# A change to a kernel

A Trainium2 kernel in raw Bass. Each change is traced through the code before it is run; then its result is given, and at the end why.

## The inputs

From the reference program:

~~~python
D_MODEL = 2048
BATCH = 1
SEQ = 256
DEPTH = 1
CHUNK = 64
Q_BLOCK = 128
MIX_WIDTH = D_MODEL
EPS = 1e-6
MLA_HEADS = 8
MLA_Q_LORA = 512
MLA_KV_LORA = 256
MLA_NOPE = 128
MLA_ROPE = 64
MLA_V = 128
ROPE_BASE = 10000.0
SB_HEADS = 8
SB_DIM = 64
FOX_HEADS = 8
FOX_DIM = 64
IN_SIZES = (MLA_Q_LORA, MLA_KV_LORA, MLA_ROPE, 3 * SB_HEADS * SB_DIM, 3 * FOX_HEADS * FOX_DIM, FOX_HEADS)
IN_WIDTH = MLA_Q_LORA + MLA_KV_LORA + MLA_ROPE + 3 * SB_HEADS * SB_DIM + 3 * FOX_HEADS * FOX_DIM + FOX_HEADS
OUT_SIZES = (MLA_HEADS * MLA_V, SB_HEADS * SB_DIM, FOX_HEADS * FOX_DIM)
D_FF = 4 * D_MODEL
kernel_name = 'hybrid_mla_stickbreak_fox_block'
_drawn_inputs = setup_inputs
def setup_inputs(seed: int = 0) -> dict:
    key = jax.random.key(seed)
    ks = jax.random.split(key, 20)
    n = jax.random.normal
    f32 = jnp.float32
    L, D = DEPTH, D_MODEL
    return {
        'x': n(ks[0], (BATCH, SEQ, D), f32),
        'c': n(ks[1], (BATCH, D), f32),
        'w_ada': n(ks[2], (L, D, 6 * D), f32) * (0.5 * D ** -0.5),
        'b_ada': n(ks[3], (L, 6 * D), f32) * 0.01,
        'norm_mix': 1.0 + 0.02 * n(ks[4], (L, D), f32),
        'w_in': n(ks[5], (L, D, IN_WIDTH), f32) * D ** -0.5,
        'q_norm': 1.0 + 0.02 * n(ks[6], (L, MLA_Q_LORA), f32),
        'w_uq': n(ks[7], (L, MLA_Q_LORA, MLA_HEADS * (MLA_NOPE + MLA_ROPE)), f32) * MLA_Q_LORA ** -0.5,
        'kv_norm': 1.0 + 0.02 * n(ks[8], (L, MLA_KV_LORA), f32),
        'w_ukv': n(ks[9], (L, MLA_KV_LORA, MLA_HEADS * (MLA_NOPE + MLA_V)), f32) * MLA_KV_LORA ** -0.5,
        'b_forget': 0.1 * n(ks[10], (L, FOX_HEADS), f32),
        'out_norm': 1.0 + 0.02 * n(ks[11], (L, MIX_WIDTH), f32),
        'w_out': n(ks[12], (L, MIX_WIDTH, D), f32) * MIX_WIDTH ** -0.5,
        'norm_ffn': 1.0 + 0.02 * n(ks[13], (L, D), f32),
        'w_ff1': n(ks[14], (L, D, D_FF), f32) * D ** -0.5,
        'w_ff2': n(ks[15], (L, D_FF, D), f32) * D_FF ** -0.5,
        'final_norm': 1.0 + 0.02 * n(ks[16], (D,), f32),
    }
def setup_inputs(seed=0):
    import zlib
    import numpy as np
    out = dict(_drawn_inputs(seed))
    spreads = {}
    factors = {'b_ada': 2.997,
     'norm_mix': 8.0,
     'q_norm': 8.0,
     'kv_norm': 8.0,
     'b_forget': 8.0,
     'out_norm': 21.845,
     'norm_ffn': 16.76,
     'final_norm': 24.563}
    for name, (base, spread) in spreads.items():
        noise = np.random.default_rng([zlib.crc32(name.encode()), seed]).standard_normal(out[name].shape)
        drawn = base * np.exp(spread * noise) if base else spread * noise
        out[name] = __import__('jax').numpy.asarray(drawn.astype(out[name].dtype))
    for name, factor in factors.items():
        out[name] = (out[name] * factor).astype(out[name].dtype)
    return out
~~~

## The kernel

This version passes the check below. Parts that the changes do not touch are left out, as marked.

~~~python
from contextlib import ExitStack
import numpy as np
import concourse.bass as bass
from concourse import mybir
P = 128
D, S, FF = 2048, 256, 8192
EPS = 1e-6
KT = D // P
H, QL, KVL, NOPE, ROPE, VD = 8, 512, 256, 128, 64, 128
DH = 64
CHUNK, ROPE_BASE = 64, 10000.0
MASKED = -1e30
BW = 512
UK = 2
UC = UK * BW
RING = 4
LOADS = 7
LAG = RING
U_IN = 8 * (KT // UK)
# ... lines 20 to 30 left out
ADA = 4
SH_A, SC_A, G_A, SH_M, SC_M, G_M = range(6)
PARTS = (1, 1, 2, 2, 2)
# ... lines 34 to 63 stand in the diff
USE_OUT = 42
USE_FFN = 46
# ... lines 66 to 70 left out
C_END = C_ID + P
K_ROT, K_COS, K_SIN, K_TRI, K_NEG, K_SEL, K_BF = np.cumsum([0, P, S, S, P, P, H]).tolist()
K_END = K_BF + 4 * P // 2
# ... lines 74 to 76 left out
AT_SB, AT_FX, AT_ML = 0, H, 2 * H
# ... lines 78 to 83 left out
def ada_at(t):
    if t < H:
        return range(A_X + 7 * t // 2, A_X + 7 * (t + 1) // 2)
    at = lambda i: A_X + 28 + 20 * min(15, i) // 15
    return range(at(t - H), at(t - H + 1))
def ada_out(j):
# ... lines 90 to 96 stand in the diff
            return at.enter_context(nc.sbuf_tensor(name, shape, dt))
        def sem(name):
            return ctx.enter_context(nc.semaphore(name))
        raw = sb("raw", [P, LOADS, UK, BW])
# ... lines 101 to 103 left out
        ada = sb("ada", [P, ADA, D // 2])
        c_rep = sb("c_rep", [P, D])
        tmp = sb("tmp", [P, 4, S])
        tmp2 = sb("tmp2", [P, 4, S])
        cols = sb("cols", [P, C_END])
        mod = sb("mod", [P, 6, KT])
# ... lines 110 to 112 left out
        half_sum = sb("half_sum", [P, 2])
        part_sum = sb("part_sum", [P, 6 * KT])
        rstd = sb("rstd", [P, 2, S])
        small = sb("small", [P, KT])
        row = sb("row", [P, 2, HEADS])
# ... lines 118 to 130 left out
        with ExitStack() as r:
            pT = sb("pT", [P, 8, S], F32, r)
# ... lines 133 to 135 left out
            v_sb = sb("v_sb", [P, 2, BW], F32, r)
            v_fx = sb("v_fx", [P, 2, BW], F32, r)
            consts = sb("consts", [P, K_END + 56], F32, r)
            with ExitStack() as v:
                xn = sb("xn", [P, KT, S], F32, v)
# ... lines 141 to 154 stand in the diff
        ident = cols[:, C_ID:C_ID + P]
        y0 = el[:, :, 0:S]
        fx, fl = tmp2[0:H, 3, :], tmp2[0:H, 2, :]
        packed = consts[:, K_BF:K_END].bitcast(BF16)
# ... lines 159 to 161 left out
        probs = [scratch(tmp)[:, i * 384:i * 384 + 384] for i in range(2)]
        ps = [ctx.enter_context(nc.psum_tensor(f"ps{i}", [P, 4, 512], F32)) for i in range(2)]
# ... lines 164 to 170 stand in the diff
        psum_ready = sem("psum_ready")
        psum_free = sem("psum_free")
        ada_done = sem("ada_done")
        silu_step = sem("silu_step")
        c_spread, c_kept = sem("c_spread"), sem("c_kept")
# ... lines 176 to 209 left out
        c_back = sem("c_back")
        result_ready = sem("result_ready")
# ... lines 212 to 218 stand in the diff
        def set_of(use):
            return quarters(split(use))
        latents = ps[0][:, 0:2, :]
        def in_use(p, b):
# ... lines 223 to 229 stand in the diff
            if b < 2:
                return pT[:, 4 * b:4 * b + 4, :]
            at = 4 * (b - 2) - (4 if b > V_BLOCKS[0] else 0)
            return qk[:, at:at + 4, :]
        def part_psum(b, use):
            return split(use) if b in V_BLOCKS else set_of(use)
        def ada_in_part(p, b):
# ... lines 237 to 253 stand in the diff
            return ps[0][:, 1, :] if pair < 4 else ps[0][:, pair % 2, :]
        @block.sync
        def _(sp):
            def load_unit(u):
                slot = u % LOADS
                if u >= LOADS:
                    sp.wait_ge(*lo_ready(u - LOADS))
# ... lines 261 to 298 stand in the diff
                    ahead += 1
                for _ in LAT_OF[t] if t < len(LAT_OF) else ():
                    load_unit(u)
                    u += 1
            load_unit(u)
# ... lines 304 to 314 left out
            for j in range(4):
                sp.wait_ge(result_ready, 4 * j + 4)
                src = (tmp, tmp2, sq, ssq)[j]
                sp.dma_start(out[:, 4 * j * S:(4 * j + 4) * S], scratch(src)).then_inc(ld_out, 16)
            sp.wait_ge(ld_out, 64)
        @block.scalar
        def _(sc):
            def hi(u):
                sc.wait_ge(raw_full[u % LOADS], 16 * (u // LOADS + 1))
# ... lines 324 to 336 left out
            def rough(n, halves=1):
                sc.wait_ge(mean_done, n)
                sc.activation(y0[:, 0:halves, :], rstd[:, 0:halves, :], ACT.Ln).then_inc(ln_step, 1)
                sc.wait_ge(ln_step, n)
                sc.activation(y0[:, 0:halves, :], y0[:, 0:halves, :], ACT.Exp, scale=-0.5).then_inc(root_done, 1)
            def mix_operand(j):
                sc.wait_ge(gain_ready, j + 1)
                sc.wait_ge(*((xn_first, j + 1) if j < 2 else (xn_rest, j // 2)))
                if j >= 2:
                    sc.wait_ge(op_lo, j - 1)
                else:
                    sc.wait_ge(psum_ready, READY_XS)
                for k in range(2):
                    ins = sc.activation(tmp[:, 2 * (j % 2) + k, :], xn[:, 2 * j + k, :], ACT.Identity,
                                        bias=mod[:, SH_A, 2 * j + k:2 * j + k + 1],
                                        scale=gain[:, 2 * j + k:2 * j + k + 1])
                ins.then_inc(t_done, 1)
                sc.wait_ge(t_done, j + 1)
                sc.activation(hT[:, 2 * j:2 * j + 2, 0, :], tmp[:, 2 * (j % 2):2 * (j % 2) + 2, :],
                              ACT.Copy).then_inc(op_hi, 1)
            def operand_hi(n, dst, bias):
                sc.wait_ge(t_ready, scaled(n) + 1)
                t = tmp[:, 2 * (n % 2):2 * (n % 2) + 2, :]
                if bias is None:
                    sc.activation(dst[:, :, 0, :], t, ACT.Copy).then_inc(op_hi, 1)
                else:
                    sc.activation(dst[:, 0, 0, :], t[:, 0, :], ACT.Identity, bias=bias[:, 0:1])
                    sc.activation(dst[:, 1, 0, :], t[:, 1, :], ACT.Identity, bias=bias[:, 1:2]).then_inc(op_hi, 1)
            sc.preload_act_table_set("natural_log_exp_and_others")
            sc.wait_ge(ld_cols, 16)
            sc.activation(c_act[:, :], cols[:, C_C:C_C + KT], ACT.Exp, scale=-1.0).then_inc(silu_step, 1)
# ... lines 368 to 375 stand in the diff
            u = RING
            for p, n in enumerate(PARTS):
                for b in range(BLOCKS):
                    for _ in range(n):
                        hi(u)
                        u += 1
                    if p == 0:
                        sc.wait_ge(unit_used, b + 1)
# ... lines 384 to 397 stand in the diff
                    elif b == 4:
                        sc.wait_ge(forget_step, 1)
                        sc.activation(fl, fx, ACT.Abs).then_inc(forget_step, 1)
                        sc.wait_ge(forget_step, 2)
                        sc.activation(fl, fl, ACT.Exp, scale=-1.0).then_inc(forget_step, 1)
                        sc.wait_ge(forget_step, 3)
# ... lines 404 to 411 stand in the diff
                        operand_hi(R_CQ + 2, lat[:, 4:6, :, :], None)
                    elif b == 7:
                        sc.wait_ge(part_done, 8 * p + 6)
                        sc.activation(qk[:, 8:12, :], qk[:, 8:12, :], ACT.Copy, scale=DH ** -0.5).then_inc(q_scaled, 1)
            dests = [q_nope[:, 0:4, :], q_nope[:, 4:8, :], rope_raw[:, :, :], k_nope[:, 0:4, :],
                     k_nope[:, 4:8, :], v_mla[:, :, 0:BW], v_mla[:, :, BW:2 * BW]]
            def read_latent(n):
                sc.wait_ge(unit_used, B_LAT + LAT_OF[n][-1] + 1)
                src = latents if n >= 5 else quarters(latents)
                sc.activation(dests[n], src, ACT.Copy, scale=(NOPE + ROPE) ** -0.5 if n < 3 else 1.0)\
                    .then_inc(latent_read, 1)
            def soft_parts(i):
# ... lines 424 to 431 left out
                sc.activation(e, e, ACT.Ln, bias=cols[:, C_ONE:C_ONE + 1]).then_inc(ln_done, 1)
            def stick_probs(i):
# ... lines 434 to 436 left out
                sc.activation(pt[:, i % 2, :], z_bank(i)[:, 0:3 * P], ACT.Exp).then_inc(stick_ready, 1)
            def soft_probs(j):
                p, at, s = probs[j % 2], soft_place(j), score_bank(j)
# ... lines 440 to 446 left out
                sc.activation(p[:, P:3 * P], s[:, P:3 * P], ACT.Exp, bias=mx[:, j, 1:2],
                              accum_out=row[:, 1, at:at + 1]).then_inc(probs_ready, 1)
# ... lines 449 to 466 left out
            def out_hi(pair):
                sc.wait_ge(out_turned, pair + 1)
                for k in range(2):
                    kt = (2 * pair + k + 8) % KT
# ... lines 471 to 474 left out
            for t in range(STEPS):
# ... lines 476 to 484 left out
                if t == 3:
                    sc.wait_ge(forget_step, 6)
                    sc.activation(foxG[32:32 + H, :], foxA[0:H, :], ACT.Copy, scale=-1.0).then_inc(neg_f_ready, 1)
# ... lines 488 to 507 left out
            out_hi(3)
            hi(B_OUT + LAG + 2)
# ... lines 510 to 517 stand in the diff
            out_hi(5)
            out_hi(6)
# ... lines 520 to 527 left out
            for j in range(8):
                if j == 0:
                    sc.wait_ge(ada_done, A_GM)
                operand_hi(R_FFN + j, hT[:, 2 * j:2 * j + 2, :, :], mod[:, SH_M, 2 * j:2 * j + 2])
            for half in range(2):
                base = B_FF + half * (U_FF1 + U_FF2)
                use1 = (USE_FF1A, USE_FF1B)[half]
                for it in range(4):
                    for b in range(2):
# ... lines 537 to 542 left out
                        sc.activation(act[:, 4 * b + 8 * it:4 * b + 8 * it + 4, 0, :], tmp2[:, :, :],
                                      ACT.Copy).then_inc(act_hi, 1)
# ... lines 545 to 561 left out
        def _(gp):
# ... lines 563 to 565 left out
            def lo(u):
                slot = u % RING
# ... lines 568 to 614 left out
            for n, at in enumerate((AT_SB, AT_FX)):
                gp.wait_ge(head_scaled, n + 1)
                for q in range(2):
                    o = o_tok[:, q, H * VD + n * BW:H * VD + (n + 1) * BW].rearrange("p (h d) -> p h d", d=DH)
                    gp.tensor_tensor(o, o, hss[:, q, at:at + H].unsqueeze(2).to_broadcast([P, H, DH]),
                                     ALU.mult).then_inc(normed, 1)
            for j in range(U_OUT - LAG):
                lo(B_OUT + LAG + j)
                if j == 8:
                    gp.memset(ssq[:, :, :], 0.0).then_inc(zeroed, 1)
# ... lines 625 to 628 left out
            gp.memset(ssq[:, :, :], 0.0).then_inc(zeroed, 1)
# ... lines 630 to 633 left out
        def _(ve):
            def lo(u):
                slot = u % RING
                ve.wait_ge(hi_done, u + 1)
                ve.tensor_tensor(w_lo[:, slot, :, :], raw[:, u % LOADS, :, :], w_hi[:, slot, :, :].bitcast(F32),
                                 ALU.subtract).then_inc(lo_vec, 1)
# ... lines 640 to 660 stand in the diff
                                        ALU.mult, ALU.add)
            def invert(n, halves=1):
                y, t, r = y0[:, 0:halves, :], tmp2[:, 0:halves, :], rstd[:, 0:halves, :]
                ve.wait_ge(root_done, n)
                ve.scalar_tensor_tensor(out=t, in0=y, scalar=-0.5, in1=y, op0=ALU.mult,
                                        op1=ALU.mult).then_inc(newton, 1)
                ve.wait_ge(newton, 2 * n - 3)
                ve.tensor_tensor(t, t, r, ALU.mult).then_inc(newton, 1)
                ve.wait_ge(newton, 2 * n - 2)
                ve.scalar_tensor_tensor(out=r, in0=t, scalar=1.5, in1=y, op0=ALU.add,
                                        op1=ALU.mult).then_inc(rstd_ready, 1)
                ve.wait_ge(rstd_ready, n)
            def make_gain(g, c, k0, n, last):
                ve.wait_ge(ada_done, last + 1)
                ve.tensor_tensor(gain[:, k0:k0 + n], mod[:, g, k0:k0 + n], cols[:, c + k0:c + k0 + n],
                                 ALU.mult).then_inc(gain_ready, 1)
# ... lines 677 to 700 left out
            def add_block(p, b):
                use, dst = in_use(p, b), part_dest(b)
# ... lines 703 to 705 left out
                ve.wait_ge(unit_used, 8 * PART_AT[p] + PARTS[p] * (b + 1))
                ve.tensor_tensor(dst, dst, part_psum(b, use), ALU.add).then_inc(part_done, 1)
                ve.wait_ge(part_done, 8 * p + b + 1)
                ve.sem_inc(psum_free, 1)
            def gate_block(use, used, step, blocks, blk, g, it):
                ve.wait_ge(unit_used, used + step * it)
                for n in range(4):
                    x = xT[:, blk + n, :]
                    ins = ve.scalar_tensor_tensor(out=x, in0=set_of(use)[:, n, :], scalar=mod[:, g, blk + n:blk + n + 1],
                                                  in1=x, op0=ALU.mult, op1=ALU.add).then_inc(x_new, 1)
# ... lines 716 to 719 left out
            for n, g in enumerate((SC_A, SC_M)):
                ve.tensor_scalar(plus_one[:, n * KT:(n + 1) * KT], cols[:, C_B + KT * g:C_B + KT * g + KT], 1.0, None,
                                 ALU.add).then_inc(one_added, 1)
            ve.wait_ge(silu_step, 1)
            den = small[:, 0:KT]
            ve.tensor_scalar(den, c_act[:, :], 1.0, None, ALU.add).then_inc(silu_step, 1)
            ve.wait_ge(silu_step, 2)
            ve.reciprocal(den, den).then_inc(silu_step, 1)
            ve.wait_ge(silu_step, 3)
# ... lines 729 to 735 stand in the diff
                ins.then_inc(gain_ready, 1)
            def mix_lo(j):
# ... lines 738 to 740 left out
            def latent_means():
# ... lines 742 to 748 left out
                ve.wait_ge(ld_const, 16)
                ve.tensor_tensor(sp[:, 0, 0:S], pT[:, T_KR, :], consts[:, K_COS:K_COS + S], ALU.mult).then_inc(kr_term, 1)
                ve.wait_ge(kr_turned, 1)
                ve.tensor_tensor(sp[:, 1, 0:S], banks[:, 1, 0:S], consts[:, K_SIN:K_SIN + S],
                                 ALU.mult).then_inc(kr_term, 1)
                ve.wait_ge(kr_term, 2)
                ve.sem_inc(psum_free, 1)
                ve.tensor_tensor(pT[:, T_KR, :], sp[:, 0, 0:S], sp[:, 1, 0:S], ALU.add).then_inc(rope_done, 1)
# ... lines 757 to 771 stand in the diff
            ve.wait_ge(rstd_ready, 1)
            for p, n in enumerate(PARTS):
                last = p + 1 == len(PARTS)
                for b in range(BLOCKS):
                    todo = list(ada_in_part(p, b))
# ... lines 777 to 787 left out
                    for a in todo[:1]:
                        ada_tile(a)
                    if not last:
                        if p == 0 and b == 6:
                            mix_lo(1)
                        if p and b == 4:
# ... lines 794 to 807 stand in the diff
                    if last and b == 3:
                        ve.tensor_scalar(fx, pT[0:H, T_F, :], cols[0:H, C_BF:C_BF + 1], None,
# ... lines 810 to 815 stand in the diff
                                        cols[:, C_QN + 2 * m:C_QN + 2 * m + 2], 0)
                    if p:
# ... lines 818 to 822 left out
            def softplus(i):
# ... lines 824 to 826 left out
                ve.scalar_tensor_tensor(out=sp[:, i % 2, :], in0=z_bank(i)[:, 0:3 * P], scalar=0.0,
                                        in1=el[:, i % 2, :], op0=ALU.max, op1=ALU.add).then_inc(softplus_done, 1)
            def soft_max(j):
                s = score_bank(j)
                ve.wait_ge(scores_done, H + j + 1)
# ... lines 832 to 838 stand in the diff
                                        (22, group_bank(4), 4 * VD, 2), (24, group_bank(5), 6 * VD, 2))[n]
                ve.wait_ge(out_ready, ready)
                ve.tensor_copy(o_tok[:, :, c:c + 2 * P].rearrange("p q (h d) -> p h q d", h=heads),
                               src.rearrange("p (h q d) -> p h q d", h=heads, q=2))\
                    .then_inc(out_read, 1)
            def sum_outputs(n):
                at, heads = ((AT_SB, 8), (AT_FX, 8), (AT_ML, 4), (AT_ML + 4, 4))[n]
                ve.wait_ge(out_squared, n + 1)
                ve.tensor_reduce(hss[:, :, at:at + heads],
                                 scratch(tmp2).rearrange("p (q h d) -> p q h d", q=2, h=heads), AX.X,
                                 ALU.add).then_inc(out_summed, 1)
            def head_mean(n, at, count, feats):
                h, r, t = hss[:, :, at:at + count], row[:, :, at:at + count], ht[:, :, at:at + count]
                ve.scalar_tensor_tensor(out=t, in0=r, scalar=EPS, in1=r, op0=ALU.mult,
                                        op1=ALU.mult).then_inc(head_step, 1)
                ve.wait_ge(head_step, n)
                return ve.scalar_tensor_tensor(out=h, in0=h, scalar=1.0 / feats, in1=t, op0=ALU.mult, op1=ALU.add)
            def head_newton(n, at, count):
                h, y, t = hss[:, :, at:at + count], hy[:, :, at:at + count], ht[:, :, at:at + count]
                ve.wait_ge(head_ln, (n // 4) * 2 + 2)
                ve.scalar_tensor_tensor(out=t, in0=y, scalar=-0.5, in1=y, op0=ALU.mult,
                                        op1=ALU.mult).then_inc(head_step, 1)
                ve.wait_ge(head_step, n + 1)
                ve.tensor_tensor(t, t, h, ALU.mult).then_inc(head_step, 1)
                ve.wait_ge(head_step, n + 2)
                ve.scalar_tensor_tensor(out=h, in0=t, scalar=1.5, in1=y, op0=ALU.add,
                                        op1=ALU.mult).then_inc(head_scaled, 1)
            def out_lo(pair):
                ve.wait_ge(op_hi, R_O + pair + 1)
                for k in range(2):
                    kt = (2 * pair + k + 8) % KT
# ... lines 870 to 932 left out
            ve.wait_ge(c_back, 1)
# ... lines 934 to 946 left out
            mean(USE_FFN, 1, 0, D).then_inc(mean_done, 1)
# ... lines 948 to 955 left out
            for half in range(2):
                base = B_FF + half * (U_FF1 + U_FF2)
                use1 = (USE_FF1A, USE_FF1B)[half]
                for it in range(8):
# ... lines 960 to 966 stand in the diff
                    ve.wait_ge(relu_done, n)
                    if n > 1:
                        ve.wait_ge(act_lo, n - 1)
                    ve.scalar_tensor_tensor(out=tmp2[:, :, :], in0=set_of(use1 + it), scalar=0.0, in1=tmp[:, :, :],
                                            op0=ALU.max, op1=ALU.mult).then_inc(relu2, 1)
# ... lines 972 to 978 left out
                if half == 0:
                    ve.wait_ge(ada_done, A_END)
# ... lines 981 to 1001 left out
        def _(pe):
# ... lines 1003 to 1005 left out
            def unit(u, banks, rhs, kt0, ready, first, last):
                slot, low = u % RING, w_lo[:, u % RING, :, :]
# ... lines 1008 to 1023 left out
            def turned_unit(u, acc, lhs, kt0, ready, first, last):
                slot, low = u % RING, w_lo[:, u % RING, :, :]
                pe.wait_ge(*ready)
# ... lines 1027 to 1043 left out
            def residual_sums(use, bank, added, squares):
                s = ps[use % 2][:, bank, 0:S]
                pe.wait_ge(ssq_done, added)
                for k in range(4):
                    pe.matmul(s, ones, ssq[:, k, :], start=(k == 0), stop=False)
                for k in range(4):
                    pe.wait_ge(sq_done, squares + k + 1)
                    ins = pe.matmul(s, ones, sq[:, k, :], start=False, stop=(k == 3))
# ... lines 1052 to 1058 stand in the diff
            pe.wait_ge(silu_step, 4)
            for h in range(2):
                for k in range(8):
                    ins = pe.matmul(crep_ps[h][:, k * P:(k + 1) * P],
                                    c_act[:, 8 * h + k:8 * h + k + 1].to_broadcast([P, P]), ident,
                                    start=True, stop=True)
                ins.then_inc(c_spread, 1)
            for k in range(KT):
                if k % 4 == 0:
# ... lines 1068 to 1074 stand in the diff
                    product(8 * PART_AT[p] + n * b, n, in_use(p, b), hT, 2 * PART_AT[p],
                            lambda j: (op_lo, PART_AT[p] + j + 1), turned=b in V_BLOCKS)
                    if p + 1 == len(PARTS) and b == 3:
# ... lines 1078 to 1089 left out
                        pe.wait_ge(ld_const, 16)
                        pe.matmul(banks[:, 1, 0:S], consts[:, K_ROT:K_ROT + P], pT[:, T_KR, :], start=True,
                                  stop=True).then_inc(kr_turned, 1)
            def latent(n):
                if n:
                    pe.wait_ge(latent_read, n)
                else:
                    pe.wait_ge(psum_free, USE_OUT)
# ... lines 1098 to 1108 left out
            def stick_scores(i):
# ... lines 1110 to 1113 left out
                if i == 0:
                    pe.wait_ge(q_scaled, 1)
                    pe.wait_ge(psum_free, USE_OUT + 1)
                if i == 2:
                    pe.wait_ge(ada_done, A_X)
# ... lines 1119 to 1131 left out
            def weigh(o, p, v, d):
                pe.matmul(o[:, 0:d], p[:, 0:P], v[:, 0, :], start=True, stop=True)
                pe.matmul(o[:, d:2 * d], p[:, P:2 * P], v[:, 0, :], start=True, stop=False)
                return pe.matmul(o[:, d:2 * d], p[:, 2 * P:3 * P], v[:, 1, :], start=False, stop=True)
            def stick_weigh(i):
                pe.wait_ge(stick_ready, i + 1)
# ... lines 1138 to 1144 stand in the diff
                n, tile, r = j % H, j % H // 2, DH * (j % 2)
                if j < 2:
                    pe.wait_ge(stick_ready, H - 1 + j)
                    pe.wait_ge(q_scaled, 2)
                elif j == 2:
# ... lines 1150 to 1172 left out
            def soft_weigh(j):
                g, n, d = out_group(j), j % H, DH if j < H else VD
                v = v_fx if j < H else v_mla
                first = j % (4 if j < H else 2) == 0
                at = 0 if first else j % (4 if j < H else 2) * 2 * d
# ... lines 1178 to 1182 left out
            def out_turn(pair):
# ... lines 1184 to 1190 left out
                for k in range(2):
                    kt = (2 * pair + k + 8) % KT
# ... lines 1193 to 1249 left out
def shape_constants():
    c = np.zeros((P, K_END), np.float32)
    m = np.arange(P)
    low = m % ROPE < ROPE // 2
    c[m[low] + ROPE // 2, K_ROT + m[low]] = -1.0
    c[m[~low] - ROPE // 2, K_ROT + m[~low]] = 1.0
    inv = np.float32(ROPE_BASE) ** (-np.arange(0, ROPE, 2, dtype=np.float32) / np.float32(ROPE))
    ang = np.arange(S, dtype=np.float32)[None, :] * inv[m % (ROPE // 2)][:, None]
    c[:, K_COS:K_COS + S] = np.cos(ang)
    c[:, K_SIN:K_SIN + S] = np.sin(ang)
    q, k = m[:, None], m[None, :]
    c[:, K_TRI:K_TRI + P] = np.where(q >= k, -1.0, 0.0)
    c[:, K_NEG:K_NEG + P] = -1.0
    small = [np.eye(P)] + [np.where(allowed, 0.0, MASKED)
                           for allowed in (q < k, k <= q, k < (q // CHUNK + 1) * CHUNK)]
    halves = (np.concatenate(small, axis=1).astype(np.float32).view(np.uint32) >> 16).astype(np.uint16)
    c[:, K_BF:K_END] = np.ascontiguousarray(halves).view(np.float32)
    for n in range(H):
        c[[n, 32 + n], K_SEL + n] = 1.0
    return c
# ... lines 1270 to 1272 left out
def kernel(x, c, w_ada, b_ada, norm_mix, w_in, q_norm, w_uq, kv_norm, w_ukv, b_forget,
# ... lines 1274 to 1286 left out
    parts += [
        uq[:, :, :NOPE].reshape(QL, -1), uq[:, :, NOPE:].reshape(QL, -1),
        ukv[:, :, :NOPE].reshape(KVL, -1), ukv[:, :, NOPE:].reshape(KVL, -1), np.roll(a(w_out)[0], -H * VD, axis=0)]
    before_out = len(parts) - 1
    for h in range(2):
        parts += [w_ff1[:, h * FF // 2:(h + 1) * FF // 2], w_ff2[h * FF // 2:(h + 1) * FF // 2]]
    parts = [units_of(w) for w in parts]
# ... lines 1294 to 1300 stand in the diff
        v = feature_columns(v)
        cols[:, at:at + v.shape[1]] = v
    cols[:, C_C:C_C + D // P] = feature_columns(a(c)[0])
    cols[:H, C_BF] = a(b_forget)[0]
# ... lines 1305 to 1311 stand in the diff
    y = nc.dram_tensor("y", (P, KT * S), F32, kind="ExternalOutput").ap()
    hybrid_block(nc, *aps, y)
    r = run_bass_kernel_spmd(nc, [{f"in_{n}": v for n, v in arrays.items()}], core_ids=[0])
    got = r.results[0]["y"]
    return np.ascontiguousarray(got.reshape(P, KT, S).transpose(2, 1, 0).reshape(1, S, D))
~~~

## The check

Each version is built for the chip and then run in the instruction-level simulator with its race detector on. The run must end, and the outputs must be finite and agree with the reference within bounds. A version can fail by a data race, a semaphore race, a deadlock, NaN or inf, wrong values, a read of memory that it has not written, or a refusal by the build. The simulator fills memory that was never written with NaN and refuses most reads of bytes that still belong to an earlier tile. The race detector takes semaphore waits and drains, with what follows from them, as order. Queue order serves between TensorE's matmuls and transposes, except in the row-tile case below; on another engine it does not order a compute instruction's write after an earlier compute instruction's read, whatever the distance. It also counts as data races, when nothing orders them, two engines on one PSUM bank and 32-partition quadrant, reads included; two matmuls from different row tiles of one tiling mode into one bank and quadrant; and two Pool instructions in which different Q7 cores both read or both write the same 16 partitions, the cores being counted from each operand's start partition. A wait on an engine's compute instruction covers its earlier compute instructions. Most reads of SBUF or PSUM bytes last written under another tensor's name are refused, padding included.

## Change 1, to the kernel above

~~~diff
--- before.py
+++ after.py
@@ -34,30 +34,33 @@
 PART_AT = (0, 1, 2, 4, 6, 8)
 BLOCKS = 8
 V_BLOCKS = (4, 7)
-A_GA, A_SHM, A_SCM, A_GM, A_END = 64, 96, 128, 160, 192
+A_GA, A_SHM, A_SCM, A_GM, A_END = 32, 64, 96, 128, 160
+WHOLE = 4
 A_EARLY = 18
 A_X, A_OUT = A_GA + A_EARLY, A_GA + A_EARLY + 48
-WIDE = 7
-A_WIDE = A_GA - A_GA % WIDE
 def ada_of(a):
-    if A_GA <= a < A_GM:
-        m, half = (a - A_GA, 1) if a < A_X else (a - A_X, 0) if a < A_OUT else (a - A_OUT + A_EARLY, 1)
+    if a < A_GA:
+        return (SC_A, SH_A)[a % 2], a // 2, None
+    if a < A_GM:
+        m, half = (a - A_GA, 0) if a < A_X else (a - A_X, 1) if a < A_OUT else (a - A_OUT + A_EARLY, 0)
         return (G_A, SH_M, SC_M)[m // KT], m % KT, half
     pair, side, half = a // 4, a % 2, a % 4 // 2
-    if a < A_GA:
-        return (SC_A, SH_A)[side], pair, half
     return G_M, pair % 8 * 2 + side, half
 def ada_part(a):
     return a - A_GA if a < A_X else a - A_X if a < A_OUT else a - A_OUT + A_EARLY
 def ada_slot(a):
-    return a % WIDE if a < A_WIDE else (a - A_WIDE) % ADA
+    return a % WHOLE if a < A_GA else (a - A_GA) % ADA
 def ada_round(a):
-    return a // WIDE + 1 if a < A_WIDE else A_WIDE // WIDE + (a - A_WIDE) // ADA + 1
+    return a // WHOLE + 1 if a < A_GA else (a - A_GA) // ADA + 1
 def ada_before(a):
-    return a - WIDE if a < A_WIDE + ADA else a - ADA
-ADA_STOPS = ((8, 9, 10, 12, 14, 16, 17, 18, 19), (19, 21, 23, 25, 27, 29, 31, 32, 32),
-             (32, 35, 38, 41, 44, 46, 48, 48, 48), (48, 51, 54, 57, 60, 62, 64, 64, 64),
-             (64, 67, 70, 73, 75, 77, 78, 80, 82))
+    return a - WHOLE if a < A_GA else A_GA - WHOLE + (a - A_GA) // 2 if a < A_GA + ADA else a - ADA
+ADA_STOPS = ((4, 4, 5, 6, 7, 8, 8, 9, 10), (10, 11, 12, 12, 13, 14, 15, 16, 16),
+             (16, 17, 18, 20, 21, 22, 24, 24, 24), (24, 25, 26, 28, 29, 30, 32, 32, 32),
+             (32, 35, 38, 41, 43, 44, 46, 48, 50))
+def ada_ahead(u):
+    if u < 6:
+        return 3 + u
+    return min(8 + (8 * (u - 6) + 12) // 13, 16 + max(0, u - 18) // 2) if u < 51 else 32 + 3 * (u - 51) // 2
 USE_XS = 0
 USE_IN = 1
 USE_LST = 37
@@ -90,7 +93,7 @@
     at = lambda i: A_OUT + (A_GM - A_OUT) * min(25, max(0, i - 4)) // 25
     return range(at(j), at(j + 1))
 T_CQ, T_CKV, T_KR, T_F = 0, 4, 6, 7
-def hybrid_block(nc, xt_in, cols_in, consts_in, w_ada, weights, out):
+def hybrid_block(nc, xt_in, cols_in, consts_in, w_whole, w_ada, weights, out):
     ctx = ExitStack()
     with ctx:
         def sb(name, shape, dt=F32, at=ctx):
@@ -141,14 +144,16 @@
             o_tok = sb("o_tok", [P, 2, D], F32, r)
             with ExitStack() as v:
                 lat = sb("lat", [P, 6, 2, S], F32R, v)
+                pt = sb("pt", [P, 2, 3 * P], F32, v)
             with ExitStack() as v:
-                ada_more = sb("ada_more", [P, WIDE - ADA, D // 2], F32, v)
-                pt = sb("pt", [P, 2, 3 * P], F32, v)
+                ada_more = sb("ada_more", [P, 4, D // 2], F32, v)
                 el = sb("el", [P, 2, 3 * P], F32, v)
                 sp = sb("sp", [P, 2, 3 * P], F32, v)
         act = sb("act", [P, HALF, 2, S], F32R)
-        ssq = sb("ssq", [P, 4, S])
-        sq = sb("sq", [P, 4, S])
+        with ExitStack() as v:
+            sb("gap", [P, S], F32, v)
+            ssq = sb("ssq", [P, 4, S], F32, v)
+            sq = sb("sq", [P, 4, S], F32, v)
         squares = (tmp, tmp2, sq, qk[:, 0:4, :])
         rope_raw = tmp
         ones = cols[:, C_ONE:C_ONE + P]
@@ -164,7 +169,8 @@
         ld_cols, ld_const, ld_out = sem("ld_cols"), sem("ld_const"), sem("ld_out")
         ld_x = [sem(f"ld_x{i}") for i in range(4)]
         raw_full = [sem(f"raw_full{i}") for i in range(LOADS)]
-        ada_full = [sem(f"ada_full{i}") for i in range(WIDE)]
+        whole_full = [sem(f"whole_full{i}") for i in range(WHOLE)]
+        ada_full = [sem(f"ada_full{i}") for i in range(ADA)]
         hi_done = sem("hi_done")
         lo_pool, lo_vec = sem("lo_pool"), sem("lo_vec")
         unit_used = sem("unit_used")
@@ -212,7 +218,9 @@
         block = ctx.enter_context(nc.Block())
         def split(use):
             if USE_OUT <= use < USE_FFN:
-                return (ps[0][:, 2:4, :], ps[1][:, 0:2, :])[(use - USE_OUT) % 2]
+                return (ps[1][:, 2:4, :], ps[0][:, 2:4, :])[(use - USE_OUT) % 2]
+            if use < USE_OUT:
+                return ps[0][:, 2 * (use % 2):2 * (use % 2) + 2, :]
             return ps[use % 2][:, 0:2, :]
         def quarters(banks):
             return banks.rearrange("p b (h t) -> p (b h) t", h=2)
@@ -223,7 +231,8 @@
             return USE_IN + 8 * p + b + (1 if USE_IN + 8 * p + b >= USE_LST else 0)
         def lo_ready(u):
             return (lo_pool, u + 1) if u < B_FF else (lo_vec, u - B_FF + 1)
-        crep_ps = [ps[h][:, 2:4, :].rearrange("p b n -> p (b n)") for h in range(2)]
+        crep_all = ps[1][:, :, :].rearrange("p b n -> p (b n)")
+        crep_ps = [crep_all[:, h * D // 2:(h + 1) * D // 2] for h in range(2)]
         def part_dest(b):
             if b in V_BLOCKS:
                 return v_sb[:, :, :] if b == V_BLOCKS[0] else v_fx[:, :, :]
@@ -237,17 +246,21 @@
             return range(ADA_STOPS[p][b], ADA_STOPS[p][b + 1])
         def ada_room(a):
             slot = ada_slot(a)
-            return ada[:, slot, :] if slot < ADA else ada_more[:, slot - ADA, :]
+            if a >= A_GA:
+                return ada[:, slot, :]
+            return (ada if slot < 2 else ada_more)[:, slot % 2 * 2:slot % 2 * 2 + 2, :].rearrange("p s n -> p (s n)")
+        def ada_landed(a):
+            return (whole_full if a < A_GA else ada_full)[ada_slot(a)]
         def scaled(n):
             return n - 16 if n >= R_FFN else n - 8
         def z_bank(i):
-            return ps[1][:, i % 3, :]
+            return (ps[0][:, 2, :], ps[0][:, 3, :], ps[1][:, 0, :])[i % 3]
         def score_bank(j):
-            return (ps[1][:, 0, :], ps[1][:, 1, :], ps[0][:, 0, :])[j % 3]
+            return (ps[0][:, 2, :], ps[0][:, 3, :], ps[0][:, 0, :])[j % 3]
         def out_group(j):
             return j // 4 if j < H else 2 + (j - H) // 2
         def group_bank(g):
-            return ps[1][:, 2 + g % 2, :]
+            return ps[1][:, g % 2, :]
         def soft_place(j):
             return AT_FX + j
         def late_bank(pair):
@@ -261,38 +274,24 @@
                 sp.dma_start(raw[:, slot, :, :].rearrange("p k n -> p (k n)"),
                              weights[u, :, :]).then_inc(raw_full[slot], 16)
             def load_ada(a):
-                if a >= WIDE:
+                if a >= WHOLE:
                     sp.wait_ge(ada_done, ada_before(a) + 1)
-                sp.dma_start(ada_room(a), w_ada[a, :, :]).then_inc(ada_full[ada_slot(a)], 16)
+                sp.dma_start(ada_room(a), w_whole[a, :, :] if a < A_GA else w_ada[a - A_GA, :, :])\
+                    .then_inc(ada_landed(a), 16)
             sp.dma_start(cols[:, :], cols_in).then_inc(ld_cols, 16)
             load_ada(0)
             for b in range(4):
                 sp.dma_start(xT[:, 4 * b:4 * b + 4, :].rearrange("p k t -> p (k t)"),
                              xt_in[:, 4 * b * S:(4 * b + 4) * S]).then_inc(ld_x[b], 16)
-            for a in range(1, 7):
-                load_ada(a)
-            u, ahead = 0, 7
-            for _ in range(LOADS + 1):
-                load_unit(u)
-                u += 1
-                if ahead < WIDE + 5:
+            ahead = 1
+            for u in range(U_IN + LOADS + 1):
+                if u == 48:
+                    sp.dma_start(consts[:, 0:K_END], consts_in).then_inc(ld_const, 16)
+                while ahead < min(ada_ahead(u), A_X + ADA - 1):
                     load_ada(ahead)
                     ahead += 1
-            for p, n in enumerate(PARTS):
-                if p + 2 == len(PARTS):
-                    sp.dma_start(consts[:, 0:K_END], consts_in).then_inc(ld_const, 16)
-                for b in range(BLOCKS):
-                    stop = ada_in_part(p, b).stop
-                    room = stop + (WIDE if stop + WIDE <= A_WIDE else ADA) - 1
-                    for _ in range(n):
-                        if ahead < room:
-                            load_ada(ahead)
-                            ahead += 1
-                        load_unit(u)
-                        u += 1
-                    while ahead < room:
-                        load_ada(ahead)
-                        ahead += 1
+                load_unit(u)
+            u = U_IN + LOADS + 1
             for t in range(STEPS):
                 while ahead < ada_at(t).stop + ADA:
                     load_ada(ahead)
@@ -368,8 +367,8 @@
             for b in range(4):
                 sc.wait_ge(ld_x[b], 16)
                 sc.activation(squares[b][:, :, :], xT[:, 4 * b:4 * b + 4, :], ACT.Square).then_inc(sq_done, 1)
+            rough(1)
             hi(0)
-            rough(1)
             mix_operand(0)
             for u in range(1, RING):
                 hi(u)
@@ -384,14 +383,15 @@
                         sc.activation(part_dest(b), part_psum(b, in_use(0, b)), ACT.Copy).then_inc(part_done, 1)
                         sc.wait_ge(part_done, b + 1)
                         sc.sem_inc(psum_free, 1)
-                        if b == 5:
-                            mix_operand(1)
-                    elif p + 1 < len(PARTS):
-                        if b == 4:
-                            mix_operand(PART_AT[p + 1])
-                        if b == (6 if n == 1 else 7):
-                            mix_operand(PART_AT[p + 2] - 1)
-                    elif b == 3:
+                    if p == 0 and b == 5:
+                        mix_operand(1)
+                    if 1 <= p < len(PARTS) - 1 and b == 4:
+                        mix_operand(PART_AT[p + 1])
+                    if 1 <= p < len(PARTS) - 1 and b == (6 if n == 1 else 7):
+                        mix_operand(PART_AT[p + 2] - 1)
+                    if p + 1 < len(PARTS):
+                        pass
+                    elif b == 2:
                         sc.wait_ge(part_done, 8 * p + 2)
                         sc.activation(sq[:, :, :], pT[:, T_CQ:T_CQ + 4, :], ACT.Square).then_inc(sq_done, 1)
                         sc.activation(tmp2[:, 0:2, :], pT[:, T_CKV:T_CKV + 2, :], ACT.Square).then_inc(sq_done, 1)
@@ -404,8 +404,8 @@
                         sc.activation(fl, fl, ACT.Ln, bias=cols[0:H, C_ONE:C_ONE + 1]).then_inc(forget_step, 1)
                         sc.wait_ge(part_done, 8 * p + 3)
                         sc.activation(qk[:, 0:4, :], qk[:, 0:4, :], ACT.Copy, scale=DH ** -0.5).then_inc(q_scaled, 1)
+                        rough(2, halves=2)
                     elif b == 5:
-                        rough(2, halves=2)
                         operand_hi(R_CQ, lat[:, 0:2, :, :], None)
                         operand_hi(R_CQ + 1, lat[:, 2:4, :, :], None)
                     elif b == 6:
@@ -510,8 +510,8 @@
             square_outputs(3)
             hi(B_OUT + LAG + 3)
             head_rough(2, AT_ML, H)
-            sc.wait_ge(c_kept, 2)
-            sc.activation(crep_ps[1], c_rep[:, D // 2:D], ACT.Copy).then_inc(c_back, 1)
+            sc.wait_ge(c_kept, 1)
+            sc.activation(crep_ps[0], c_rep[:, 0:D // 2], ACT.Copy).then_inc(c_back, 1)
             for j in range(4, 7):
                 hi(B_OUT + LAG + j)
             out_hi(4)
@@ -640,21 +640,23 @@
             def ada_tile(a):
                 room = ada_room(a)
                 g, kt, half = ada_of(a)
-                if A_GA <= a < A_GM:
+                if a < A_GA:
+                    first, last, part, c = True, True, None, crep_all
+                elif a < A_GM:
                     m = ada_part(a)
-                    second = a >= A_OUT or A_X <= a < A_X + A_EARLY
-                    part, c = part_sum[:, m:m + 1], crep_ps[half]
+                    last = a >= A_OUT or A_X <= a < A_X + A_EARLY
+                    first, part, c = not last, part_sum[:, m:m + 1], crep_ps[half]
                 else:
-                    second = half == 1
-                    part, c = half_sum[:, a % 2:a % 2 + 1], crep_ps[half] if a < A_GA else c_rep[:, half * D // 2:(half + 1) * D // 2]
+                    first, last = half == 0, half == 1
+                    part, c = half_sum[:, a % 2:a % 2 + 1], c_rep[:, half * D // 2:(half + 1) * D // 2]
                 bias = cols[:, C_B + KT * g + kt:C_B + KT * g + kt + 1] if g not in (SC_A, SC_M) else \
                     plus_one[:, kt:kt + 1] if g == SC_A else plus_one[:, KT + kt:KT + kt + 1]
-                ve.wait_ge(ada_full[ada_slot(a)], 16 * ada_round(a))
+                ve.wait_ge(ada_landed(a), 16 * ada_round(a))
                 if a >= 2:
                     ve.wait_ge(ada_done, a - 1)
                 ve.tensor_tensor_reduce(out=room, in0=room, scale=1.0,
-                                        scalar=part if second else bias, in1=c, op0=ALU.mult, op1=ALU.add,
-                                        accum_out=mod[:, g, kt:kt + 1] if second else part
+                                        scalar=bias if first else part, in1=c, op0=ALU.mult, op1=ALU.add,
+                                        accum_out=mod[:, g, kt:kt + 1] if last else part
                                         ).then_inc(ada_done, 1)
             def mean(use, bank, half, width):
                 return ve.tensor_scalar(rstd[:, half, :], ps[use % 2][:, bank, 0:S], 1.0 / width, EPS,
@@ -729,7 +731,7 @@
             ve.tensor_tensor(c_act[:, :], cols[:, C_C:C_C + KT], den, ALU.mult).then_inc(silu_step, 1)
             ve.wait_ge(one_added, 2)
             def mix_gain(j):
-                ve.wait_ge(ada_done, 8 * j + 8)
+                ve.wait_ge(ada_done, 4 * j + 4)
                 for k in range(2 * j, 2 * j + 2):
                     ins = ve.tensor_scalar(gain[:, k:k + 1], mod[:, SC_A, k:k + 1],
                                            cols[:, C_MIX + k:C_MIX + k + 1], None, ALU.mult)
@@ -757,15 +759,14 @@
             def normed_tiles(b):
                 ve.tensor_tensor(xn[:, 4 * b:4 * b + 4, :], xT[:, 4 * b:4 * b + 4, :],
                                  rstd[:, 0, :].unsqueeze(1).to_broadcast([P, 4, S]), ALU.mult).then_inc(xn_rest, 1)
-            ve.wait_ge(c_spread, 1)
+            ve.wait_ge(c_spread, 2)
             ada_tile(0)
-            ada_tile(1)
+            ve.tensor_copy(c_rep[:, :], crep_all).then_inc(c_kept, 1)
             ve.wait_ge(psum_ready, READY_XS)
             mean(USE_XS, 0, 0, D).then_inc(mean_done, 1)
             ve.wait_ge(mean_done, 1)
             ve.sem_inc(psum_free, 1)
-            ve.wait_ge(c_spread, 2)
-            for a in range(2, 8):
+            for a in range(1, 4):
                 ada_tile(a)
             mix_gain(0)
             mix_lo(0)
@@ -794,14 +795,11 @@
                             mix_lo(PART_AT[p + 1])
                         if p and b == 7:
                             mix_lo(PART_AT[p + 2] - 1)
-                    if p == 2 and b >= 6:
-                        h = b - 6
-                        ve.tensor_copy(c_rep[:, h * D // 2:(h + 1) * D // 2], crep_ps[h]).then_inc(c_kept, 1)
-                    if last and b == 5:
+                    if last and b == 6:
                         operand_lo(R_CQ, lat[:, 0:2, :, :], None)
                         operand_lo(R_CQ + 1, lat[:, 2:4, :, :], None)
                         scaled_pair(R_CQ + 2, pT[:, T_CKV:T_CKV + 2, :], cols[:, C_KVN:C_KVN + 2], 1)
-                    if last and b == 6:
+                    if last and b == 7:
                         operand_lo(R_CQ + 2, lat[:, 4:6, :, :], None)
                     for a in todo[1:]:
                         ada_tile(a)
@@ -810,6 +808,7 @@
                                          ALU.add).then_inc(forget_step, 1)
                     if last and b == 4:
                         latent_means()
+                    if last and b == 5:
                         invert(2, halves=2)
                         for m in range(2):
                             scaled_pair(R_CQ + m, pT[:, T_CQ + 2 * m:T_CQ + 2 * m + 2, :],
@@ -832,7 +831,7 @@
                 ve.tensor_reduce(mx[:, j, 0:1], s[:, 0:P], AX.X, ALU.max, negate=True).then_inc(max_done, 1)
                 ve.tensor_reduce(mx[:, j, 1:2], s[:, P:3 * P], AX.X, ALU.max, negate=True).then_inc(max_done, 1)
             def read_group(n):
-                ready, src, c, heads = ((4, ps[1][:, 3, :], H * VD, 4), (8, ps[1][:, 3, :], H * VD + 4 * DH, 4),
+                ready, src, c, heads = ((4, ps[1][:, 1, :], H * VD, 4), (8, ps[1][:, 1, :], H * VD + 4 * DH, 4),
                                         (12, group_bank(0), H * VD + H * DH, 4),
                                         (16, group_bank(1), H * VD + H * DH + 4 * DH, 4),
                                         (18, group_bank(2), 0, 2), (20, group_bank(3), 2 * VD, 2),
@@ -960,7 +959,7 @@
                     for j in range(8):
                         lo(base + LAG + 8 * it + j)
                         if half == 0 and j == 1 and it == 0:
-                            ve.wait_ge(c_kept, 2)
+                            ve.wait_ge(c_kept, 1)
                         if half == 0 and j % 2 == 1:
                             ada_tile(A_GM + 4 * it + j // 2)
                     n = 8 * half + it + 1
@@ -1052,7 +1051,7 @@
                 ins.then_inc(psum_ready, 1)
             def keep_warm(n):
                 for _ in range(n):
-                    pe.matmul(ps[1][:, 0, 0:S], pT[:, 0, 0:P], pT[:, 0, :], start=True, stop=True)
+                    pe.matmul(ps[0][:, 3, 0:S], pT[:, 0, 0:P], pT[:, 0, :], start=True, stop=True)
             pe.wait_ge(warm_ready, 1)
             keep_warm(4)
             pe.wait_ge(ld_cols, 16)
@@ -1068,7 +1067,7 @@
                     pe.wait_ge(sq_done, k // 4 + 1)
                 ins = pe.matmul(ps[0][:, 0, 0:S], ones, squares[k // 4][:, k % 4, :], start=(k == 0), stop=(k == KT - 1))
             ins.then_inc(psum_ready, 1)
-            pe.wait_ge(ada_done, 6)
+            pe.wait_ge(ada_done, 3)
             keep_warm(5)
             for p, n in enumerate(PARTS):
                 for b in range(BLOCKS):
@@ -1138,7 +1137,7 @@
                 if i == 4:
                     pe.wait_ge(out_read, 1)
                 at = i % 4 * 2 * DH
-                weigh(ps[1][:, 3, at:at + 2 * DH], pt[:, i % 2, :], v_sb[:, :, i * DH:(i + 1) * DH],
+                weigh(ps[1][:, 1, at:at + 2 * DH], pt[:, i % 2, :], v_sb[:, :, i * DH:(i + 1) * DH],
                       DH).then_inc(out_ready, 1)
             def soft_scores(j):
                 s = score_bank(j)
@@ -1294,7 +1293,9 @@
     parts[before_out] = parts[before_out][[8 * b + k for b, k in zip(OUT_BLOCK, OUT_K)]]
     weights = np.concatenate(parts)
     ada = a(w_ada)[0].T.reshape(6, KT, P, D)
-    ada = np.stack([ada[g, kt, :, half * (D // 2):(half + 1) * (D // 2)] for g, kt, half in map(ada_of, range(A_END))])
+    whole = np.stack([ada[g, kt] for g, kt, _ in map(ada_of, range(A_GA))])
+    ada = np.stack([ada[g, kt, :, half * (D // 2):(half + 1) * (D // 2)]
+                    for g, kt, half in map(ada_of, range(A_GA, A_END))])
     cols = np.zeros((P, C_END), f32)
     for at, v in ((C_B, a(b_ada)[0]), (C_MIX, a(norm_mix)[0]), (C_FFN, a(norm_ffn)[0]),
                   (C_OUT, a(out_norm)[0]), (C_FIN, final_norm), (C_QN, a(q_norm)[0]), (C_KVN, a(kv_norm)[0])):
@@ -1305,7 +1306,7 @@
     cols[:, C_ONE:C_ONE + P] = 1.0
     cols[:, C_ID:] = np.eye(P, dtype=f32)
     xt = a(x)[0].reshape(S, KT, P).transpose(2, 1, 0).reshape(P, -1)
-    arrays = {"xt": xt, "cols": cols, "consts": shape_constants(), "ada": ada, "weights": weights}
+    arrays = {"xt": xt, "cols": cols, "consts": shape_constants(), "whole": whole, "ada": ada, "weights": weights}
     arrays = {n: np.ascontiguousarray(v) for n, v in arrays.items()}
     nc = bacc.Bacc("TRN2", target_bir_lowering=False, num_devices=1, dynamic_dma_scratch_size=1024)
     aps = [nc.dram_tensor(f"in_{n}", v.shape, F32, kind="ExternalInput").ap() for n, v in arrays.items()]
~~~

### Trace

1. The hunks, in order.
- Constants: `A_GA` becomes 32, tiles below it are whole rows of 2048, and slots, rounds, `ada_before`, `ADA_STOPS` and `ada_ahead` are new.
- Signature: adds `w_whole`.
- SBUF: `pt` moves beside `lat`; `ada_more` becomes 4 half rows; a `gap` stands before `ssq` and `sq`.
- Semaphores: `whole_full[4]`, `ada_full[4]`.
- PSUM: `split(use)` for `use < USE_OUT` stays in `ps[0]`; `crep_all` takes all four banks of `ps[1]`; `z_bank`, `score_bank`, `group_bank`, `read_group` and `keep_warm` move.
- SP: one load loop.
- ScalarE: `rough(1)` before `hi(0)`, latent squares at b=2, `rough(2)` at b=4, `c_back` restores half 0.
- VectorE: `ada_tile` has first/last, `c_kept` counts to 1, latent work is split over b=4..7.
- Host: `whole` and `ada` arrays.

2. Whole-tile slots. Tile 0 is `ada[:, 0:2]`, tile 1 `ada[:, 2:4]`, tile 2 `ada_more[:, 0:2]`, tile 3 `ada_more[:, 2:4]`. Tile 4 waits for `ada_done` 1. Tiles 28 and 29 are the last in `ada`. Tile 32 has `ada_before` 28, 33 has 28, 34 and 35 have 29; slots 0,1 lie over tile 28 and 2,3 over tile 29. Tile 36 follows 32. Rounds: tile 28 waits for 16*8 on `whole_full[0]`, tile 32 for 16 on `ada_full[0]`. Each semaphore has one load in flight, since the next waits for the consumer. The slots agree.

3. Can the SP queue lock up? Before unit 5, `ada_ahead` is 8, so tile 7 needs `ada_done` 4, which the prologue gives without units. Tile 8 goes before unit 7 and needs tile 4, done at p=0, b=1. Middle: tile 24 goes before unit 36 and needs tile 20; unit 35 needs low part 28, which needs unit 24 used, in part 2. Tile 24 is first wanted at p=3, b=0. Last: tile 49 goes before unit 63 (32+18=50) and needs tile 45, done by b=5. No cycle appears in the printed waits.

4. SBUF. The second scope was 12+3+3+3 = 21 KiB and is now 16+3+3 = 22 KiB; `lat` plus `pt` is 15 KiB. The 1 KiB `gap` matches the growth. `pt` lies over `ada_more`, whose last tile is 31, in part 3; `lat` is written in part 4 after `t_ready` from VectorE, whose increments cover earlier instructions.

5. ScalarE and VectorE order in part 4. VectorE means come at b=4, `rough(2)` on ScalarE at b=4, `invert(2)` at VectorE b=5, then scaled pairs; ScalarE takes them at b=5 and b=6. VectorE `operand_lo` at b=6 follows ScalarE's b=5 high parts. ScalarE has reached high parts well beyond b=4's units when it waits for the mean, so no cycle is seen.

6. PSUM roles, old to new. Old `ps[1][0:2]` becomes `ps[0][2:4]`; old `ps[1][2:4]` becomes `ps[1][0:2]`; old `ps[0][2:4]` becomes `ps[1][2:4]`. `split` before `USE_OUT` obeys this, as do `keep_warm`, `score_bank`, `z_bank`, `group_bank`, and `split(USE_OUT)`. `z_bank(2)` overwrites `crep_ps[0]` only after `ada_done` reaches `A_X` = 50, which is the wait at `i == 2`. Half 1 serves tiles 50 to 97, and `c_back` restores half 0.

7. Is every reader of the old `ps[1][0:2]` moved? `mean` is printed unchanged: `ps[use % 2][:, bank, 0:S]`. `mean(USE_XS, 0, 0, D)` is `ps[0]` bank 0, right. `mean(USE_FFN, 1, 0, D)` is `ps[0]` bank 1, right. The statistics of the latents have number `USE_LST = 37`: `in_use` skips it, giving 36 to b=3 and 38 to b=4. 37 is odd, so `mean` on it reads `ps[1]`, while `split(37)` is now `ps[0][:, 2:4, :]`. Before the change both were `ps[1][:, 0:2]`.

8. Who calls `mean` with half 1? Both printed calls have half 0 and width D, while `invert(2, halves=2)` needs both halves of `rstd`. The first lines of `latent_means` and the PE lines that define `banks` are left out; the `half` and `width` parameters point to calls there. Two forms are possible. If PE writes `split(USE_LST)`, the mean reads banks 0 or 1 of `ps[1]`, which hold `crep_all`. If PE writes `ps[USE_LST % 2]`, it overwrites `crep_ps[0]` while tiles 41 to 43 of part 4 still read it, with no order between PE and VectorE: a race on the bank. Either form goes wrong.

9. Follow the first form, since `banks` is the name used for what `split` returns. Columns 0:256 of bank 0 are silu(c) of features 0 to 255, repeated on all partitions. For a negative c, silu is negative, down to about -0.28. Times 1/512 plus 1e-6 this stays negative in about half of the columns. `rough(2, halves=2)` then applies `ACT.Ln` to `rstd`, and the logarithm of a negative value is NaN. `Exp` keeps it, `invert` spreads it to `rstd`, and `scaled_pair` puts it into the query and key-value latents. VectorE reads these banks after `c_spread`, so this read raises no race first.

10. The remaining places. Host order `whole`, `ada`, `weights` fits the signature. `first` and `last` in `ada_tile` pass bias then part, and whole tiles take the bias straight into `mod`. `mix_gain` waits 4j+4, two features with two tiles each. `c_kept` has one increment and both printed waits ask for 1. `tensor_copy` of `crep_all` follows `c_spread` 2. No further fault shows.

11. Weighing. Loads, slots and roles in the attention phase hold together. The unmoved `mean` against the moved `split(37)`, with `crep_all` in all of `ps[1]`, is the fault. The unseen definition of `banks` decides between NaN from the logarithm and a bank race. The forecast is NaN in the latent statistics, with the race as the next candidate.

Verdict before the run: it produces NaN or inf (chance of passing: 22 in 100).

### Result

The version passed the check. It also gave the right result on a Trainium2 chip.

## Why change 1 passed

A near version failed with a data race:

~~~text
PsumBankConflict: PSUM bank conflict (core 0): Activation READ(ps1) and the earlier DVE READ(ps1) both use PSUM bank 4, partitions 0-31, and nothing orders them: the earlier instruction is DVE instruction #61 and engine Activation is only synchronized with DVE instructions through #58.
[cut]
~~~

From that version to this one:

~~~diff
--- before.py
+++ after.py
@@ -390,7 +390,4 @@
                     if 1 <= p < len(PARTS) - 1 and b == (6 if n == 1 else 7):
                         mix_operand(PART_AT[p + 2] - 1)
-                    if p == 2 and b < 2:
-                        h = b
-                        sc.activation(c_rep[:, h * D // 2:(h + 1) * D // 2], crep_ps[h], ACT.Copy).then_inc(c_kept, 1)
                     if p + 1 < len(PARTS):
                         pass
@@ -514,5 +511,5 @@
             hi(B_OUT + LAG + 3)
             head_rough(2, AT_ML, H)
-            sc.wait_ge(c_kept, 2)
+            sc.wait_ge(c_kept, 1)
             sc.activation(crep_ps[0], c_rep[:, 0:D // 2], ACT.Copy).then_inc(c_back, 1)
             for j in range(4, 7):
@@ -765,4 +762,5 @@
             ve.wait_ge(c_spread, 2)
             ada_tile(0)
+            ve.tensor_copy(c_rep[:, :], crep_all).then_inc(c_kept, 1)
             ve.wait_ge(psum_ready, READY_XS)
             mean(USE_XS, 0, 0, D).then_inc(mean_done, 1)
@@ -962,5 +960,5 @@
                         lo(base + LAG + 8 * it + j)
                         if half == 0 and j == 1 and it == 0:
-                            ve.wait_ge(c_kept, 2)
+                            ve.wait_ge(c_kept, 1)
                         if half == 0 and j % 2 == 1:
                             ada_tile(A_GM + 4 * it + j // 2)
~~~

The riskiest place is PSUM `ps[1]`. `crep_all` now fills all four of its banks, and `ada_tile` on VectorE reads them for every whole tile. In the near version ScalarE also read them, through `sc.activation(c_rep[...], crep_ps[h], ACT.Copy)` at `p == 2 and b < 2`. The message names two reads of `ps1`, by Activation and DVE, on bank 4, with ScalarE synchronized only through DVE instruction #58 and the earlier read being #61. The only printed VectorE reads of `ps[1]` before that copy in the near version are those of `ada_tile`.

The deciding rule is in the PSUM page of the Trainium skill and in the message: two engines on one bank and quadrant collide, reads included.

This version does the copy with `ve.tensor_copy(c_rep[:, :], crep_all)`, after `ve.wait_ge(c_spread, 2)`. The copy and the tile reads then share one engine, so they cannot form this two-engine conflict. The kernel before the change also copied on VectorE, at `p == 2 and b >= 6`.

One increment of `c_kept` matches both waits for 1. ScalarE's later write to `crep_ps[0]` uses the lower two banks of `ps[1]`, while tiles 50 to 97 read half 1 in the upper two. VectorE waits for `c_back`, and the tiles from `A_OUT` read half 0 again.

The trace in hindsight. Step 8 went wrong. It took `mean(use, bank, half, width)` to be called with `USE_LST`, on the strength of its `half` and `width` parameters and of `invert(2, halves=2)`, with no such call printed. The only printed uses of the latent banks, `banks[:, 1, 0:S]` on VectorE and in `pe.matmul(banks[:, 1, 0:S], ...)`, follow a name and not `ps[use % 2]`. Step 9 noticed that name and still built a NaN on the assumed call. No printed line calls `mean` with 37, and the pass excludes a wrong bank there.

The PE race in step 8 rested on the same kind of guess. Step 7's statement that `mean` on 37 would read `ps[1]` is true but has no printed caller. Step 11 named this unprinted call as the fault, and the verdict of NaN fell with it.

Step 10 checked the copy to `c_rep` only for its order after `c_spread` and its semaphore count. It never asked which engine should make it, though `ada_tile` reads the same banks. Step 6 named `c_back` but did not state that banks 4 and 5 are apart from half 1 in banks 6 and 7. The passing version has neither fault forecast.

To carry over. When a change spreads a PSUM operand over more banks or moves its copy, list every engine that reads those banks, since two unordered reads by different engines already conflict. Do not base a fault on a helper's call that no printed line makes.
